# A change to a kernel

A Trainium2 kernel in Tile. Each change is traced through the code before it is run; then its result is given, and at the end why.

## The inputs

From the reference program:

~~~python
D_MODEL = 1024
BATCH = 1
SEQ = 256
DEPTH = 2
CHUNK = 64
Q_BLOCK = 128
ROPE_THETA = 10000.0
LN_EPS = 1e-5
RMS_EPS = 1e-6
DN_ALPHA = (2 * DEPTH) ** 0.25
DN_BETA = (8 * DEPTH) ** -0.25
N_MIXERS = 2
N_MLA = (DEPTH + 1) // 2
N_DSA = DEPTH // 2
MLA_HEADS = 8
MLA_NOPE = 128
MLA_ROPE = 64
MLA_V = 128
MLA_Q_RANK = 384
MLA_KV_RANK = 256
MLA_IN = MLA_Q_RANK + MLA_KV_RANK + MLA_ROPE
DSA_HEADS = 8
DSA_HEAD_DIM = D_MODEL // DSA_HEADS
IDX_HEADS = 8
IDX_DIM = 64
DSA_TOPK_MAX = 256
DSA_HD = DSA_HEADS * DSA_HEAD_DIM
DSA_IN = 3 * DSA_HD + IDX_HEADS * IDX_DIM + IDX_DIM + IDX_HEADS
PEER_HEADS = 8
PEER_NKEYS = 128
PEER_EXPERTS = PEER_NKEYS * PEER_NKEYS
PEER_QDIM = 256
PEER_TOPK = 16
PEER_TOK_BLOCK = 128
HEAD_DIM = 64
SB_HEADS = 8
MOBA_HEADS = 8
SB_WIDTH = SB_HEADS * HEAD_DIM
MOBA_WIDTH = MOBA_HEADS * HEAD_DIM
SB_Q_BLOCK = 128
MOBA_BLOCK = 256
MOBA_TOPK = 3
MOBA_Q_CHUNK = 128
ROPE_THETA_2 = 500000.0
ROPE_DIM = HEAD_DIM // 4
_drawn_inputs = setup_inputs
def setup_inputs(seed=0):
    out = dict(first_inputs(seed))
    for name, value in second_inputs(seed + 1).items():
        if name != "x":
            out[name + "_2"] = value
    return out
def setup_inputs(seed=0):
    import zlib
    import numpy as np
    out = dict(_drawn_inputs(seed))
    spreads = {}
    factors = {'mla_q_norm': 8.0, 'mla_kv_norm': 8.0}
    for name, (base, spread) in spreads.items():
        noise = np.random.default_rng([zlib.crc32(name.encode()), seed]).standard_normal(out[name].shape)
        drawn = base * np.exp(spread * noise) if base else spread * noise
        out[name] = __import__('jax').numpy.asarray(drawn.astype(out[name].dtype))
    for name, factor in factors.items():
        out[name] = (out[name] * factor).astype(out[name].dtype)
    return out
~~~

## The kernel

This version passes the check below. Parts that the changes do not touch are left out, as marked.

~~~python
import math
from contextlib import ExitStack, nullcontext
import numpy as np
import concourse.bass as bass
import concourse.tile as tile
from concourse import mybir
F32 = mybir.dt.float32
F32R = mybir.dt.float32r
BF = mybir.dt.bfloat16
F16 = mybir.dt.float16
U32 = mybir.dt.uint32
AF = mybir.ActivationFunctionType
# ... lines 13 to 16 left out
T = 256
# ... lines 18 to 24 left out
class Stream:
# ... lines 26 to 33 left out
        self.tc, self.nsplit, self.tail, self.pri = tc, nsplit, None, 0
    def _load(self, upto):
        while self.loads <= min(upto, len(self.plan) - 1):
            ap = self.plan[self.loads][1]
            r = self.raw.tile([128, 1024], F32, name="raw")
            self.last = self.nc.sync.dma_start(r[:, :ap.shape[-1]], ap)
            self.raws[self.loads] = r
            self.loads += 1
    def _split(self, upto):
        nc = self.nc
        while self.splits <= min(upto, len(self.plan) - 1):
# ... lines 45 to 49 left out
            with self.tc.high_priority(offset=self.pri):
                hi = pool.tile([128, 1024], F32R, name="whi")
                lo = pool.tile([128, 1024], F32R, name="wlo")
                nc.scalar.activation(hi[:, :w], r[:, :w], AF.Copy)
                eng = nc.gpsimd if self.plan[i][2] else nc.vector
                eng.tensor_tensor(lo[:, :w], r[:, :w], hi[:, :w].bitcast(F32), ALU.subtract)
            self.parts[i] = (hi, lo)
            self.splits += 1
            self._load(i + self.nraw)
    def group(self, keys):
# ... lines 60 to 63 left out
        return [self.parts.pop(i + j) for j in range(n)]
    def get(self, key):
# ... lines 66 to 69 left out
        return self.parts.pop(i)
FFN_OUT = {3: (0,), 4: (1, 2), 5: (3, 4), **{c: (c - 1,) for c in range(6, 19)}}
DOWN_ORDER = list(range(4, 128)) + list(range(4))
def make_plan(I, stages):
    plan = []
    def add(key, ap, pool=False, tail=False):
        plan.append((key, ap, pool, tail))
    for s in stages:
        if s == "mla":
            for k in range(8):
                add("mla_in", I["mla_in"][k], False, k > 4)
            for k in range(2):
                add("ukv_v", I["ukv_v"][k])
            add("uq_rope", I["uq_rope"][:, 0:1024])
            add("uq_rope", I["uq_rope"][:, 1024:1536])
# ... lines 85 to 95 stand in the diff
            l = int(s[4])
            for k in range(4):
                add("peer_q0", I["peer_q0"][l, k])
# ... lines 99 to 105 stand in the diff
            l = int(s[3])
            for nm in ("q_mb", "k_mb", "v_mb"):
                for k in range(4):
                    add(nm, I[nm][l, k])
            for nm in ("q_sb", "k_sb"):
                for k in range(4):
                    add(nm, I[nm][l, k])
            for k in range(4):
                add("v_sb", I["v_sb"][l, k])
            for k in range(16):
                add("gates", I["gates"][l, k])
            for k in range(8):
                add("branch", I["branch"][l, k])
            for k in range(8):
                add("w_out", I["w_out"][l, k], False, k > 3)
        elif s[:3] == "ffn":
            l = int(s[3])
            for k in range(4):
                add("ffn_in", I["ffn_in"][l, k])
            for c in range(2, 22):
                add("ffn_gate", I["ffn_gate"][l, c - 2])
                add("ffn_up", I["ffn_up"][l, c - 2])
                for k in FFN_OUT.get(c, ()):
                    add("ffn_down", I["ffn_down"][l, k])
            for c in range(18, 22):
                add("ffn_down", I["ffn_down"][l, c], False, True)
    return plan
class Build:
    def __init__(self, ctx, tc, I, out, stages):
        self.ctx, self.tc, self.nc, self.I, self.out = ctx, tc, tc.nc, I, out
        nc = tc.nc
        self.cst = ctx.enter_context(tc.tile_pool(name="cst", bufs=1))
        self.big = ctx.enter_context(tc.tile_pool(name="big", bufs=2))
        self.ps = ctx.enter_context(tc.tile_pool(name="ps", bufs=1, space=PSUM))
        self.dram = ctx.enter_context(tc.tile_pool(name="dram", bufs=1, space=DRAM))
        self.st = Stream(ctx, tc, make_plan(I, stages))
# ... lines 142 to 149 left out
        self.bg = []
    def acc(self):
        return self.ps.tile([128, 512], F32, name="acc", tag="acc", bufs=4)
    def acc4(self):
        return [[self.acc() for _ in range(2)] for _ in range(2)]
    def wk(self):
        return self.ps.tile([128, 512], F32, name="wk", tag="wk", bufs=4)
    def mmS(self, out, whi, wlo, xh, xl, nk, off=0):
        mm = self.nc.tensor.matmul
# ... lines 159 to 163 left out
    def mmM(self, outs, whi, wlo, xh, xl, cols, first, last):
        mm = self.nc.tensor.matmul
# ... lines 166 to 171 left out
    HALVES = [slice(0, 512), slice(512, 1024)]
    def proj(self, key, n, kk, cols, accs, xh, xl, each=None, head=1, tail=1):
        k, w = 0, len(cols) // kk
        while k < n:
            m = head if k == 0 else tail if k == n - tail else 1
            parts = self.st.group([key] * m)
            for a in range(2):
                outs = [accs[a][c][:, :cols[c].stop - cols[c].start] for c in range(w)]
                self.mmB([(hi, lo, xh[:, r, a * 128:a * 128 + 128], xl[:, r, a * 128:a * 128 + 128],
                           cols[j * w:j * w + w], r == 0, r == n * kk - 1)
                          for i, (hi, lo) in enumerate(parts) for j in range(kk) for r in ((k + i) * kk + j,)],
                         outs, k == 0 and head > 1)
            k += m
            if each:
                each()
    def mmB(self, jobs, outs, late):
        mm = self.nc.tensor.matmul
        if not late:
            for hi, lo, xh, xl, cols, first, last in jobs:
                if last:
                    for o, c in zip(outs, cols):
                        self.mmM([o], hi, lo, xh, xl, [c], first, last)
                else:
                    self.mmM(outs, hi, lo, xh, xl, cols, first, last)
            return
        for hi, lo, xh, xl, cols, first, last in jobs:
            for w, s in ((hi, first), (lo, False)):
                for o, c in zip(outs, cols):
                    mm(o, xh, w[:, c], start=s, stop=False)
        for hi, lo, xh, xl, cols, first, last in jobs:
            for o, c in zip(outs, cols):
                mm(o, xl, hi[:, c], start=False, stop=last)
    def split(self, pool, src, shape, nm, bufs=None):
# ... lines 205 to 207 left out
        nc.scalar.activation(hi, src, AF.Copy)
        nc.vector.tensor_tensor(lo, src, hi.bitcast(F32), ALU.subtract)
        return hi, lo
    def tick(self, n=1):
        for _ in range(n):
            while self.bg:
                try:
                    next(self.bg[0])
                    break
                except StopIteration:
                    self.bg.pop(0)
    def drain(self):
        while self.bg:
            self.tick()
    def new_xT(self):
        h = self.big.tile([128, 8, T], F32R, name="xTh", tag="big")
        l = self.big.tile([128, 8, T], F32R, name="xTl", tag="big")
        return h, l
    def load_res(self, pool):
# ... lines 227 to 244 stand in the diff
        for g in range(2):
            b = self.wk()
            for j in range(4):
                k = 4 * g + j
                nc.tensor.transpose(b[:, j * 128:j * 128 + 128], z[:, a, k * 128:k * 128 + 128], self.ident)
# ... lines 250 to 262 stand in the diff
        self.gb = self.lnp.tile([128, 2, D], F32, name="gb")
        with self.tc.issue_after(self.st.last.ins) if self.nln == 0 else nullcontext():
            for j in range(2):
                self.nc.sync.dma_start(self.gb[:, j], self.I["ln_rows"][self.nln, j:j + 1, :].to_broadcast([128, D]))
    def layernorm(self, accs, res):
        nc, ln, gb, p = self.nc, self.nln, self.gb, self.lnp
        self.nln += 1
        z = p.tile([128, 2, D], F32, name="z")
        if not self.last:
            self.xh, self.xl = self.new_xT()
        dst = None if self.last else self.dram.tile([T, D], F32, name=f"xd{ln}")
        for a in range(2):
            s6 = p.tile([128, 2, 6], F32, name="s6", bufs=2)
            mv = p.tile([128, 4], F32, name="mv", bufs=2)
            for h in range(2):
                c = self.HALVES[h]
                nc.vector.scalar_tensor_tensor(z[:, a, c], res[:, a, c], ALPHA, accs[a][h],
                                               op0=ALU.mult, op1=ALU.add)
                nc.vector.bn_stats(s6[:, h], z[:, a, c])
            nc.vector.bn_aggr(mv[:, 0:2], s6)
            nc.vector.tensor_scalar(mv[:, 2:3], mv[:, 1:2], 1e-5, None, op0=ALU.add)
            nc.gpsimd.tensor_tensor(mv[:, 3:4], mv[:, 2:3], self.mhalf, ALU.pow)
            for c in self.HALVES:
                nc.vector.scalar_tensor_tensor(z[:, a, c], z[:, a, c], mv[:, 0:1], gb[:, 0, c],
                                               op0=ALU.subtract, op1=ALU.mult)
            for c in self.HALVES:
                nc.vector.scalar_tensor_tensor(z[:, a, c], z[:, a, c], mv[:, 3:4], gb[:, 1, c],
                                               op0=ALU.mult, op1=ALU.add)
# ... lines 291 to 316 left out
    def tpose(self, dst, src, off, n):
        nc = self.nc
        for i in range(0, n, 2):
# ... lines 320 to 326 left out
            if (i // 2) % 2 == 0:
                nc.scalar.activation(o, b[:, :m * 256], AF.Copy)
            else:
                nc.vector.tensor_copy(o, b[:, :m * 256])
    def halves0(self, p, n, nm):
        e = [p.tile([128, n, T], F32, name=f"{nm}{j}") for j in range(2)]
# ... lines 333 to 335 left out
    def softmax(self, p, s, bias0, bias1, scale):
        nc = self.nc
        sm = p.tile([128, 8], F32, name="asm", bufs=3)
        P = p.tile([128, 384], F32, name="P", bufs=3)
        parts = ((bias0, 128, 0), (bias1, 256, 128))
        for j, (bias, w, o) in enumerate(parts):
            nc.vector.tensor_tensor_reduce(P[:, o:o + w], s[:, o:o + w], bias, 1.0, FLOOR, ALU.add, ALU.max, sm[:, j:j + 1])
        nc.vector.tensor_scalar(sm[:, 2:4], sm[:, 0:2], -scale, None, op0=ALU.mult)
        for j, (_, w, o) in enumerate(parts):
            nc.scalar.activation(P[:, o:o + w], P[:, o:o + w], AF.Exp, bias=sm[:, 2 + j:3 + j], scale=scale,
                                 accum_out=sm[:, 4 + j:5 + j])
        nc.vector.reciprocal(sm[:, 6:8], sm[:, 4:6])
        for j, (_, w, o) in enumerate(parts):
            nc.vector.tensor_scalar(P[:, o:o + w], P[:, o:o + w], sm[:, 6 + j:7 + j], None, op0=ALU.mult)
        return P
    def ptrans(self, p, P):
        nc = self.nc
        b = self.wk()
        for j in range(3):
            nc.tensor.transpose(b[:, j * 128:j * 128 + 128], P[:, j * 128:j * 128 + 128], self.ident)
        PT = p.tile([128, 384], F32, name="PT", bufs=2)
        nc.scalar.activation(PT, b[:, :384], AF.Copy)
        return PT
    def pv(self, PT, v, h, dv, out):
        mm = self.nc.tensor.matmul
# ... lines 361 to 370 stand in the diff
            PT[i - 1] = self.ptrans(p, P.pop(i - 1))
            if i in outs:
                self.outp(okey, [O.pop(outs[i])], outs[i], oa)
            o = self.wk()
            self.pv(PT.pop(i - 1), v, i - 1, 128, o[:, :256])
            O[i - 1] = self.split(op, o[:, :256], [128, 256], "oT")
        self.ln_begin()
        self.outp(okey, [O.pop(k) for k in range(4, 8)], 4, oa)
    def outp(self, key, ops, k, oa, n=8):
        parts = self.st.group([key] * len(ops))
        for a in range(2):
            t = slice(a * 128, a * 128 + 128)
            self.mmB([(hi, lo, oh[:, t], ol[:, t], self.HALVES, k + i == 0, k + i == n - 1)
                      for i, ((oh, ol), (hi, lo)) in enumerate(zip(ops, parts))], oa[a], False)
    def mla(self):
        nc, I, st, tc = self.nc, self.I, self.st, self.tc
        with ExitStack() as c0:
            res = self.load_res(c0.enter_context(tc.tile_pool(name="res", bufs=1)))
            st.tail = c0.enter_context(tc.tile_pool(name="tail", bufs=4, side="right"))
            c1 = ExitStack()
            p = c1.enter_context(tc.tile_pool(name="mla", bufs=1))
            mask = p.tile([128, 256], F32, name="cmask")
            nc.gpsimd.dma_start(mask, I["cmask"])
            cos = p.tile([128, 2, 64], F32, name="cos")
            sin = p.tile([128, 2, 64], F32, name="sin")
            nc.gpsimd.dma_start(cos, I["cos64"])
            nc.gpsimd.dma_start(sin, I["sin64"])
            gn = p.tile([128, 640], F32, name="gn")
# ... lines 399 to 405 stand in the diff
            junk = p.tile([128, 384], F32, name="junk", bufs=2)
            srcs = [(1, 384, 256), (0, 0, 384)]
            for a in range(2):
                sm = p.tile([128, 8], F32, name="rsm", bufs=2)
                for j, o, w in srcs:
                    nc.scalar.activation(junk[:, :w], accs[a][j][:, :w], AF.Square, accum_out=sm[:, j:j + 1])
                    nc.vector.tensor_scalar(sm[:, 2 + j:3 + j], sm[:, j:j + 1], 1.0 / w, 1e-6,
                                            op0=ALU.mult, op1=ALU.add)
                nc.gpsimd.tensor_tensor(sm[:, 4:6], sm[:, 2:4], self.mhalf.to_broadcast([128, 2]), ALU.pow)
                nc.vector.tensor_copy(h[:, a, 640:704], accs[a][1][:, 256:320])
                t = slice(a * 128, a * 128 + 128)
                for j, o, w in srcs:
                    nc.vector.scalar_tensor_tensor(h[:, a, o:o + w], accs[a][j][:, :w], sm[:, 4 + j:5 + j],
                                                   gn[:, o:o + w], op0=ALU.mult, op1=ALU.mult)
                for ks in ((3, 4), (0, 1, 2)):
                    b = self.wk()
                    for i, k in enumerate(ks):
                        nc.tensor.transpose(b[:, i * 128:i * 128 + 128], h[:, a, k * 128:k * 128 + 128], self.ident)
                    s = slice(ks[0], ks[-1] + 1)
                    bv = b[:, :len(ks) * 128].rearrange("p (k t) -> p k t", k=len(ks))
                    nc.scalar.activation(ch[:, s, t], bv, AF.Copy)
                    nc.vector.tensor_tensor(cl[:, s, t], bv, ch[:, s, t].bitcast(F32), ALU.subtract)
            va = self.acc4()
            qa = [[self.wk()] for _ in range(2)]
            def jobs(a, k0, ks, parts, cols, n):
                t = slice(a * 128, a * 128 + 128)
                return [(*w, ch[:, k, t], cl[:, k, t], c, k == k0, k == k0 + n - 1) for k, w, c in zip(ks, parts, cols)]
            v0, v1, r0 = st.group(["ukv_v", "ukv_v", "uq_rope"])
            for a in range(2):
                self.mmB(jobs(a, 3, (3, 4), (v0, v1), [self.HALVES] * 2, 2), va[a], True)
                self.mmB(jobs(a, 0, (0, 1), (r0, r0), [self.HALVES[:1], self.HALVES[1:]], 3), qa[a], True)
            r1 = st.get("uq_rope")
            for a in range(2):
                self.mmB(jobs(a, 0, (2,), (r1,), [self.HALVES[:1]], 3), qa[a], False)
            v = p.tile([128, 2, 1024], F32, name="v")
            for a in range(2):
                nc.scalar.activation(v[:, a, 0:512], va[a][0], AF.Copy)
                nc.vector.tensor_copy(v[:, a, 512:1024], va[a][1])
            qr = p.tile([128, 2, 512], F32, name="qr")
            for a in range(2):
                nc.scalar.activation(qr[:, a], qa[a][0], AF.Copy)
            kr = self.rope(p, h[:, :, 640:704], cos, sin, 1, 64, "kr")
            kr2 = p.tile([128, 2, 128], F32, name="kr2")
# ... lines 449 to 455 stand in the diff
                hi, lo = st.get("ukv_k")
                for j in range(4):
                    if j % 2 == 0:
                        b = self.wk()
                    self.mmS(b[:, (j % 2) * 256:(j % 2) * 256 + 256], hi, lo, ch[:, 3:5], cl[:, 3:5], 2, off=j * 256)
                    if j % 2:
                        nc.vector.tensor_copy(knT[:, 4 * g + j - 1:4 * g + j + 1, :].rearrange("p a t -> p (a t)"), b)
            def qnope(g):
                hi, lo = st.get("uq_nope")
                b = self.wk()
                for j in range(2):
                    self.mmS(b[:, j * 256:j * 256 + 256], hi, lo, ch, cl, 3, off=j * 384)
                nc.scalar.activation(qnT[:, 2 * g:2 * g + 2, :].rearrange("p a t -> p (a t)"), b, AF.Copy)
            def score(hd):
                b = self.wk()
                for a in range(2):
                    w = 128 * (a + 1)
                    s = b[:, a * 128:a * 128 + w]
                    q = slice(a * 128, a * 128 + 128)
                    nc.tensor.matmul(s, qnT[:, hd, q], knT[:, hd, :w], start=True, stop=False)
                    nc.tensor.matmul(s, qrT[:, hd // 2, q], krT[hd % 2][:, 0, :w], start=False, stop=True)
                return b
            knope(0)
            qnope(0)
            b = self.wk()
            for a in range(2):
                nc.tensor.transpose(b[:, a * 128:a * 128 + 128], kr2[:, a], self.ident)
            for j in range(2):
                nc.scalar.activation(krT[j][j * 64:j * 64 + 64, 0, :], b[j * 64:j * 64 + 64, :256], AF.Copy)
# ... lines 485 to 493 stand in the diff
    def dsa(self):
        nc, I, st, tc = self.nc, self.I, self.st, self.tc
        with ExitStack() as c0:
            res = self.load_res(c0.enter_context(tc.tile_pool(name="res", bufs=1)))
# ... lines 498 to 503 stand in the diff
            for w in (64, 128):
                for nm in ("cos", "sin"):
# ... lines 506 to 517 stand in the diff
            kT = p.tile([128, 8, T], F32, name="kT")
            def index(q):
                wi = q.tile([128, 2, 8], F32, name="wi")
                nc.vector.tensor_scalar(wi, hx[:, :, 576:584], (8 ** -0.5) * (64 ** -0.5), None, op0=ALU.mult)
                ki = self.rope(q, hx[:, :, 512:576], tb["cos", 64], tb["sin", 64], 1, 64, "ki")
                k2 = q.tile([128, 2, 128], F32, name="k2")
                for j in range(2):
                    nc.vector.tensor_copy(k2[:, :, j * 64:j * 64 + 64], ki)
                qi = self.rope(q, hx[:, :, 0:512], tb["cos", 64], tb["sin", 64], 8, 64, "qi")
                yield
                yield
                b = self.wk()
                for a in range(2):
                    nc.tensor.transpose(b[:, a * 128:a * 128 + 128], k2[:, a], self.ident)
                for j in range(2):
                    nc.scalar.activation(kiT[j][j * 64:j * 64 + 64, 0, :], b[j * 64:j * 64 + 64, :256], AF.Copy)
                yield
                qiT = q.tile([128, 4, T], F32, name="qiT")
                self.tpose(qiT, qi, 0, 4)
                yield
                sc = q.tile([128, 384], F32, name="sc")
                for hd in range(8):
                    b = self.wk()
# ... lines 541 to 546 left out
                    for a in range(2):
                        c = slice(a * 128, a * 128 + 128 * (a + 1))
                        if hd == 0:
                            nc.vector.tensor_scalar(sc[:, c], r[:, c], wi[:, a, hd:hd + 1], None, op0=ALU.mult)
                        else:
                            nc.vector.scalar_tensor_tensor(sc[:, c], r[:, c], wi[:, a, hd:hd + 1], sc[:, c],
                                                           op0=ALU.mult, op1=ALU.add)
                    yield
                for a in range(2):
                    c = slice(a * 128, a * 128 + 128 * (a + 1))
                    m = mask[:, 128:256] if a == 0 else mask
                    nc.vector.tensor_tensor(sc[:, c], sc[:, c], m, ALU.add)
                for r in range(8):
                    for a in range(2):
                        c = slice(a * 128, a * 128 + 128 * (a + 1))
                        m8 = q.tile([128, 8], F32, name="m8", bufs=4)
                        nc.vector.max(m8, sc[:, c])
                        nc.vector.match_replace(sc[:, c], m8, sc[:, c], FLOOR)
                    yield
                for a in range(2):
                    c = slice(a * 128, a * 128 + 128 * (a + 1))
                    nc.vector.tensor_scalar(bias[a], sc[:, c], -2e38, NEG, op0=ALU.is_gt, op1=ALU.mult)
                yield
            def rotate(q, src, dst):
                for hf in range(2):
# ... lines 572 to 578 stand in the diff
                b = self.wk()
                for a in range(2):
                    w = 128 * (a + 1)
                    nc.tensor.matmul(b[:, a * 128:a * 128 + w], qT[:, hd, a * 128:a * 128 + 128], kT[:, hd, :w],
# ... lines 583 to 621 stand in the diff
        nc, I, st, tc = self.nc, self.I, self.st, self.tc
        st.pri = PRI
        with ExitStack() as c0:
            sp = c0.enter_context(tc.tile_pool(name="pstage", bufs=1))
            AD = self.dram.tile([64, 128, 512], F32, name=f"AD{l}")
            IG = sp.tile([128, 4, T], F16, name="IG")
            c1 = ExitStack()
            rp = c1.enter_context(tc.tile_pool(name="proute", bufs=1))
            V = [rp.tile([128, 2, 8, 16], F32, name=f"V{a}") for a in range(2)]
            X = [rp.tile([128, 2, 8, 16], U32, name=f"X{a}") for a in range(2)]
            P16 = [rp.tile([128, 8, 16], U32, name=f"P{a}") for a in range(2)]
# ... lines 633 to 640 left out
            def pair(hd, ss):
                for a in range(2):
                    for side in range(2):
                        topk16(rp, V[a][:, side, hd], X[a][:, side, hd], ss[:, side, a, :], 128)
                    yield
                for a in range(2):
                    cd = rp.tile([128, 16, 16], F32, name="cand", bufs=2)
                    nc.vector.tensor_tensor(cd, V[a][:, 0, hd, :, None].to_broadcast([128, 16, 16]),
                                            V[a][:, 1, hd, None, :].to_broadcast([128, 16, 16]), ALU.add)
                    topk16(rp, best[:, a, hd], P16[a][:, hd], cd.rearrange("p a b -> p (a b)"), 256)
                    yield
            def to_hk(src, j, a):
                b = self.wk()
# ... lines 654 to 662 left out
            def select():
                e = rp.tile([128, 16, 16], F32, name="ge")
                gs = rp.tile([128, 2, 16], F32, name="gs")
                bv = best.rearrange("p a h k -> p (a h) k")
# ... lines 667 to 715 left out
            ac = [[self.acc()] for _ in range(2)]
# ... lines 717 to 739 left out
            def gates():
# ... lines 741 to 745 left out
                for t0 in range(0, T, TB):
# ... lines 747 to 754 left out
                    for q in range(TB // 4):
# ... lines 756 to 761 left out
                        bv = b.rearrange("p (t i) -> p i t", t=4)
# ... lines 763 to 792 left out
            oa = self.acc4()
# ... lines 794 to 805 left out
            for k in range(125):
                m = 4 if k == 124 else 1
                while len(ops) < m + 2 and k + len(ops) < 128:
                    ops.append(act(k + len(ops)))
                if k + 2 == 64:
                    gc.close()
                    st.tail = c0.enter_context(tc.tile_pool(name="tail", bufs=4))
                    res = self.load_res(c0.enter_context(tc.tile_pool(name="res", bufs=1)))
                    self.ln_begin()
                self.outp("peer_up", ops[:m], k, oa, n=128)
                ops = ops[m:]
                fetch(k + 8)
            st.pri = 0
            self.layernorm(oa, res)
    def mix(self, l):
        nc, I, st, tc = self.nc, self.I, self.st, self.tc
        with ExitStack() as c0:
            res = self.load_res(c0.enter_context(tc.tile_pool(name="res", bufs=1)))
            st.tail = c0.enter_context(tc.tile_pool(name="tail", bufs=4, side="right"))
            c1 = ExitStack()
            p = c1.enter_context(tc.tile_pool(name="mixo", bufs=1))
            oT = [[p.tile([128, 4, T], F32R, name=f"o{j}{x}") for x in "hl"] for j in range(2)]
            sig = p.tile([128, 16, T], F32, name="sig")
            c2 = ExitStack()
            p = c2.enter_context(tc.tile_pool(name="mix", bufs=1))
# ... lines 831 to 833 left out
            nc.sync.dma_start(smf, I["smask"])
            smask = p.tile([128, 128], BF, name="smask")
            nc.vector.tensor_copy(smask, smf)
            idb = p.tile([128, 128], BF, name="idb")
            nc.vector.tensor_copy(idb, self.ident)
            tri = p.tile([128, 2, 128], F32, name="tri")
            nc.sync.dma_start(tri, I["tri"])
            cos = p.tile([128, 2, 16], F32, name="cos")
# ... lines 842 to 848 stand in the diff
                ac = [[self.acc()] for _ in range(2)]
                self.proj(nm, 4, 2, self.HALVES, ac, self.xh, self.xl, each=lambda: self.tick(ticks), head=head)
                nc.scalar.activation(t_[:, 0], ac[0][0], AF.Copy)
                nc.vector.tensor_copy(t_[:, 1], ac[1][0])
                return t_
            def proj_S(nm, put, ticks):
                for c in range(4):
                    if c % 2 == 0:
                        b = self.acc()
                    hi, lo = st.get(nm)
                    self.mmS(b[:, (c % 2) * 256:(c % 2) * 256 + 256], hi, lo, self.xh, self.xl, 8)
                    if c % 2:
                        put(c - 1, b)
                    self.tick(ticks)
            def put_halves(e, c, b):
                for j in range(2):
                    r = slice(j * 64, j * 64 + 64)
                    o = e[j][r, c:c + 2, :].rearrange("p a t -> p (a t)")
                    if j == 0:
                        nc.scalar.activation(o, b[r, :], AF.Copy)
                    else:
                        nc.vector.tensor_copy(o, b[r, :])
            def prope(x):
# ... lines 872 to 874 left out
                for a in range(2):
# ... lines 876 to 880 left out
                    nc.vector.tensor_tensor(v[:, a, :, 0:16], t1[:, a], t2[:, a], ALU.add)
# ... lines 882 to 884 left out
            def moba():
                qT = p.tile([128, 4, T], F32, name="mqT")
                self.tpose(qT, q_mb, 0, 4)
                yield
                for i in range(0, 4, 2):
                    b = self.wk()
# ... lines 891 to 895 left out
                yield
                P, PT = {}, {}
                for i in range(10):
                    if i < 8:
                        b = self.wk()
# ... lines 901 to 904 left out
                        P[i] = self.softmax(p, b, cmask[:, 128:256], cmask, 0.125)
                    if 1 <= i < 9:
                        PT[i - 1] = self.ptrans(p, P.pop(i - 1))
                    yield
                    if 2 <= i:
                        h = i - 2
                        if h % 2 == 0:
                            o = self.wk()
                        self.pv(PT.pop(h), v_mb, h, 64, o[(h % 2) * 64:(h % 2) * 64 + 64, :256])
                        if h % 2:
                            put_o(1, h // 2, o)
                    yield
            def stick():
                mm = nc.tensor.matmul
                S, Z, W = {}, {}, {}
# ... lines 920 to 945 stand in the diff
                        if h % 2 == 0:
                            o = self.wk()
                        self.pv(W.pop(h), v_sb, h, 64, o[(h % 2) * 64:(h % 2) * 64 + 64, :256])
                        if h % 2:
                            put_o(0, h // 2, o)
                    yield
            self.bg = []
            q_mb = proj_M("q_mb", 0, 3)
# ... lines 954 to 957 left out
            self.bg.append(moba())
            q_sb = p.tile([128, 4, T], F32, name="q_sb")
            proj_S("q_sb", lambda c, b: nc.scalar.activation(q_sb[:, c:c + 2, :].rearrange("p a t -> p (a t)"), b,
                                                             AF.Copy, scale=0.125), 2)
            proj_S("k_sb", lambda c, b: put_halves(kz["ksb"], c, b), 2)
            v_sb = proj_M("v_sb", 2)
            self.bg.append(stick())
            for c in range(16):
                if c % 2 == 0:
                    b = self.acc()
                hi, lo = st.get("gates")
                self.mmS(b[:, (c % 2) * 256:(c % 2) * 256 + 256], hi, lo, self.xh, self.xl, 8)
                if c % 2:
                    nc.scalar.activation(sig[:, c - 1:c + 1, :].rearrange("p a t -> p (a t)"), b, AF.Copy)
                self.tick(2)
            self.drain()
            c2.close()
            for j in range(4):
                nc.scalar.activation(sig[:, j::4, :], sig[:, j::4, :], AF.Sigmoid)
            oa = self.acc4()
            mg = []
            mp = c0.enter_context(tc.tile_pool(name="mixg", bufs=1, side="right"))
# ... lines 980 to 995 left out
    def ffn(self, l):
        nc, I, st, tc = self.nc, self.I, self.st, self.tc
        with ExitStack() as c0:
            p = c0.enter_context(tc.tile_pool(name="ffn", bufs=2))
            res = self.load_res(p)
            st.tail = c0.enter_context(tc.tile_pool(name="tail", bufs=4, side="right"))
            hs = []
            ac = [[self.acc()] for _ in range(2)]
            self.proj("ffn_in", 4, 2, self.HALVES, ac, self.xh, self.xl, head=3)
            h0 = p.tile([128, 2, 256], F32, name="h0")
            s0 = p.tile([128, 2, 256], F32, name="s0")
            for a in range(2):
                nc.scalar.activation(s0[:, a], ac[a][0][:, 0:256], AF.Silu)
                nc.vector.tensor_tensor(h0[:, a], ac[a][0][:, 256:512], s0[:, a], ALU.mult)
            oa = self.acc4()
            for c in range(2, 22):
                b = self.wk()
                for j, nm in enumerate(("ffn_gate", "ffn_up")):
                    self.mmS(b[:, j * 256:j * 256 + 256], *st.get(nm), self.xh, self.xl, 8)
                if c == 2:
                    bt = self.wk()
# ... lines 1017 to 1020 left out
                    for j in range(2):
                        hs.append(self.split(p, bt[:, j * 256:j * 256 + 256], [128, T], "hf", bufs=5))
                s = p.tile([128, T], F32, name="silu")
                nc.scalar.activation(s, b[:, 0:256], AF.Silu)
                h = p.tile([128, T], F32, name="hf")
                nc.vector.tensor_tensor(h, b[:, 256:512], s, ALU.mult)
                hs.append(self.split(p, h, [128, T], "hf", bufs=5))
                for k in FFN_OUT.get(c, ()):
                    self.outp("ffn_down", [hs.pop(0)], k, oa, n=22)
            self.ln_begin()
            self.outp("ffn_down", hs, 18, oa, n=22)
# ... lines 1032 to 1044 stand in the diff
def prepare(inp):
    A = {}
    f = lambda n: np.ascontiguousarray(inp[n], dtype=inp[n].dtype)
    cc = np.ascontiguousarray
    def S(w):
        k, n = w.shape
        return w.reshape(k // 128, 128, n // 128, 128).transpose(2, 1, 0, 3).reshape(n // 128, 128, k)
    def M(w):
        return w.reshape(w.shape[0] // 128, 128, w.shape[1])
# ... lines 1054 to 1057 left out
    A["xT"] = cc(inp["x"][0].T.reshape(8, 128, T).transpose(1, 0, 2))
    A["mla_in"] = cc(M(inp["mla_w_in"][0]))
    uq, ukv = inp["mla_w_uq"][0], inp["mla_w_ukv"][0]
    A["uq_rope"] = cc(uq[:, :, 128:].reshape(3, 128, 512).transpose(1, 0, 2).reshape(128, 1536))
    A["uq_nope"] = cc(S(uq[:, :, :128].reshape(384, 1024)).reshape(4, 2, 128, 384).transpose(0, 2, 1, 3).reshape(4, 128, 768))
    A["ukv_k"] = cc(S(ukv[:, :, :128].reshape(256, 1024)).reshape(2, 4, 128, 256).transpose(0, 2, 1, 3).reshape(2, 128, 1024))
    A["ukv_v"] = cc(M(ukv[:, :, 128:].reshape(256, 1024)))
    A["mla_o"] = cc(M(inp["mla_w_o"][0]))
    A["mla_norm"] = cc(np.concatenate([inp["mla_q_norm"][0], inp["mla_kv_norm"][0]])[None])
    w = inp["dsa_w_in"][0]
    A["dsa_idx"] = cc(M(w[:, 3072:]))
    A["dsa_qkv"] = cc(np.stack([M512(w[:, c * 512:c * 512 + 512]) for c in range(6)]))
    A["dsa_o"] = cc(M(inp["dsa_w_o"][0]))
    A["peer_q0"] = cc(np.stack([M512(inp["peer_w_q"][l][:, :512]) for l in range(2)]))
    A["peer_q"] = cc(np.stack([S(inp["peer_w_q"][l][:, 512:]) for l in range(2)]))
    A["peer_keys"] = cc(inp["peer_sub_keys"].transpose(0, 4, 2, 1, 3))
    A["peer_down"] = cc(inp["peer_w_down"].reshape(2, 128, 128, 8, 128).transpose(0, 1, 4, 3, 2).reshape(2, 128, 128, 1024))
# ... lines 1075 to 1107 left out
    tri = np.zeros((128, 2, 128), np.float32)
# ... lines 1109 to 1118 left out
def body(tc, I, out, stages=STAGES):
    with ExitStack() as ctx:
        Build(ctx, tc, I, out, stages).run(stages)
def kernel(**inputs):
# ... lines 1123 to 1126 left out
    I = {k: nc.dram_tensor(f"in_{k}", v.shape, mybir.dt.from_np(v.dtype), kind="ExternalInput").ap()
# ... lines 1128 to 1133 left out
~~~

## The check

Each version is built for the chip and then run in the instruction-level simulator with its race detector on. The run must end, and the outputs must be finite and agree with the reference within bounds. A version can fail by a data race, a semaphore race, a deadlock, NaN or inf, wrong values, a read of memory that it has not written, or a refusal by the build. The simulator fills memory that was never written with NaN and refuses most reads of bytes that still belong to an earlier tile. Tile gives a tile its slot at its first write; tiles of one tag take their slots in the order in which the code first writes them, while other ready work may be reordered; a deadlock over slots is found when the kernel is built.

## Change 1, to the kernel above

~~~diff
--- before.py
+++ after.py
@@ -85,11 +85,11 @@
             for key, i in MLA_ORDER:
                 add(key, I[key][i], False, key == "mla_o" and i > 3)
         elif s == "dsa":
-            for k in range(8):
-                add("dsa_idx", I["dsa_idx"][k])
             for c in range(6):
                 for k in range(4):
                     add("dsa_qkv", I["dsa_qkv"][c, k])
+                for k in range(8 if c == 0 else 0):
+                    add("dsa_idx", I["dsa_idx"][k])
             for k in range(8):
                 add("dsa_o", I["dsa_o"][k], False, k > 3)
         elif s[:4] == "peer":
@@ -99,7 +99,7 @@
             for k in range(12):
                 add("peer_q", I["peer_q"][l, k])
             for i, k in enumerate(DOWN_ORDER):
-                add("peer_down", I["peer_down"][l, k], i % 4 == 3)
+                add("peer_down", I["peer_down"][l, k], i % (2 if i < 40 else 4) == 1)
             for k in range(128):
                 add("peer_up", I["peer_up"][l, k], False, k > 123)
         elif s[:3] == "mix":
@@ -227,18 +227,21 @@
         r = pool.tile([128, 2, D], F32, name="xres")
         self.nc.gpsimd.dma_start(r, self.xd.rearrange("(a p) d -> p a d", p=128))
         return r
-    def start_x(self):
-        nc = self.nc
-        with self.tc.tile_pool(name="x0", bufs=1) as p:
-            f = p.tile([128, 8, T], F32, name="x0")
-            self.xh, self.xl = self.new_xT()
-            for k in range(0, 8, 2):
-                nc.sync.dma_start(f[:, k:k + 2], self.I["xT"][:, k:k + 2])
-                self.st._load(k // 2)
-            for k in range(8):
-                nc.scalar.activation(self.xh[:, k], f[:, k], AF.Copy)
-                nc.vector.tensor_tensor(self.xl[:, k], f[:, k], self.xh[:, k].bitcast(F32), ALU.subtract)
+    def start_x(self, n):
+        f = self.x0c.enter_context(self.tc.tile_pool(name="x0", bufs=1)).tile([128, 8, T], F32, name="x0")
+        self.xh, self.xl = self.new_xT()
+        self.x0 = f
+        for k in range(0, 8, 2):
+            self.nc.sync.dma_start(f[:, k:k + 2], self.I["xT"][:, k:k + 2])
+            self.st._load(k // 2)
+        for k in range(n):
+            self.xsplit(k)
         self.xd = self.I["x"]
+    def xsplit(self, k):
+        if k < 8:
+            h = self.xh[:, k]
+            self.last_act = self.nc.scalar.activation(h, self.x0[:, k], AF.Copy)
+            self.nc.vector.tensor_tensor(self.xl[:, k], self.x0[:, k], h.bitcast(F32), ALU.subtract)
     def to_T(self, p, z, a):
         nc = self.nc
         t = slice(a * 128, a * 128 + 128)
@@ -250,13 +253,16 @@
             s = slice(4 * g, 4 * g + 4)
             bv = b.rearrange("p (k t) -> p k t", k=4)
             h, l = self.xh[:, s, t], self.xl[:, s, t]
-            nc.scalar.activation(h, bv, AF.Copy)
+            self.last_act = nc.scalar.activation(h, bv, AF.Copy)
             if a == 0:
                 f = p.tile([128, 4, 128], F32, name="fT", bufs=2)
                 nc.scalar.activation(f, bv, AF.Copy)
                 nc.gpsimd.tensor_tensor(l, f, h.bitcast(F32), ALU.subtract)
             else:
                 nc.vector.tensor_tensor(l, bv, h.bitcast(F32), ALU.subtract)
+    def exp_table(self):
+        with self.tc.issue_after(self.last_act.ins):
+            self.nc.scalar.preload_act_table_set("natural_log_exp_and_others")
     def ln_begin(self):
         self.lnc = ExitStack()
         self.lnp = self.lnc.enter_context(self.tc.tile_pool(name="ln", bufs=1, side="right"))
@@ -361,10 +367,10 @@
         c = slice(h * dv, h * dv + dv)
         mm(out, v[:, 0, c], PT[:, 0:256], start=True, stop=False)
         mm(out[:, 128:256], v[:, 1, c], PT[:, 256:384], start=False, stop=True)
-    def attend(self, p, op, first, score, bias0, bias1, scale, v, okey, oa, outs, extra={}):
-        P, PT, O = {0: first}, {}, {}
+    def attend(self, p, op, P, score, bias0, bias1, scale, v, okey, oa, outs, extra={}):
+        PT, O = {}, {}
         for i in range(1, 9):
-            if i < 8:
+            if i < 8 and i not in P:
                 P[i] = self.softmax(p, score(i), bias0, bias1, scale)
             if i in extra:
                 extra[i]()
@@ -399,7 +405,10 @@
             nc.gpsimd.dma_start(gn, I["mla_norm"].to_broadcast([128, 640]))
             krT = self.halves0(p, 1, "krT")
             accs = self.acc4()
-            self.proj("mla_in", 8, 1, [slice(0, 384), slice(384, 704)], accs, self.xh, self.xl, tail=3)
+            nx = iter(range(2, 8))
+            def each():
+                self.xsplit(next(nx, 8))
+            self.proj("mla_in", 8, 1, [slice(0, 384), slice(384, 704)], accs, self.xh, self.xl, each=each, tail=3)
             h = p.tile([128, 2, 704], F32, name="h")
             ch = p.tile([128, 5, T], F32R, name="ch")
             cl = p.tile([128, 5, T], F32R, name="cl")
@@ -449,7 +458,7 @@
             for j in range(2):
                 nc.vector.tensor_copy(kr2[:, :, j * 64:j * 64 + 64], kr)
             qr = self.rope(p, qr, cos, sin, 8, 64, "qrr")
-            knT = p.tile([128, 8, T], F32, name="knT")
+            knT = self.x0
             qnT = p.tile([128, 8, T], F32, name="qnT")
             qrT = p.tile([128, 4, T], F32, name="qrT")
             def knope(g):
@@ -485,9 +494,9 @@
             self.tpose(qrT, qr, 0, 4)
             oa = self.acc4()
             with tc.tile_pool(name="mlao", bufs=5) as op:
-                first = self.softmax(p, score(0), mask[:, 128:256], mask, 192 ** -0.5)
+                P = {0: self.softmax(p, score(0), mask[:, 128:256], mask, 192 ** -0.5)}
                 qnope(1)
-                self.attend(p, op, first, score, mask[:, 128:256], mask, 192 ** -0.5, v, "mla_o", oa, {3: 0, 5: 1, 6: 2, 7: 3},
+                self.attend(p, op, P, score, mask[:, 128:256], mask, 192 ** -0.5, v, "mla_o", oa, {3: 0, 5: 1, 6: 2, 7: 3},
                             {1: lambda: knope(1), 2: lambda: qnope(2), 4: lambda: qnope(3)})
             c1.close()
             self.layernorm(oa, res)
@@ -498,6 +507,7 @@
             st.tail = c0.enter_context(tc.tile_pool(name="tail", bufs=4, side="right"))
             c1 = ExitStack()
             p = c1.enter_context(tc.tile_pool(name="dsa", bufs=1))
+            self.exp_table()
             mask = p.tile([128, 256], F32, name="cmask")
             nc.sync.dma_start(mask, I["cmask"])
             tb = {}
@@ -506,12 +516,7 @@
                     tb[nm, w] = p.tile([128, 2, w], F32, name=f"{nm}{w}")
                     nc.sync.dma_start(tb[nm, w], I[f"{nm}{w}"])
             kiT = self.halves0(p, 1, "kiT")
-            accs = self.acc4()
-            self.proj("dsa_idx", 8, 1, [slice(0, 292), slice(292, 584)], accs, self.xh, self.xl, head=3)
             hx = p.tile([128, 2, 584], F32, name="hx")
-            for a in range(2):
-                nc.scalar.activation(hx[:, a, 0:292], accs[a][0][:, :292], AF.Copy)
-                nc.vector.tensor_copy(hx[:, a, 292:584], accs[a][1][:, :292])
             bias = [p.tile([128, 128], F32, name="bias0"), p.tile([128, 256], F32, name="bias1")]
             qkv = [p.tile([128, 2, 1024], F32, name=f"qkv{j}") for j in range(3)]
             qT = p.tile([128, 8, T], F32, name="qT")
@@ -572,7 +577,6 @@
                     c = slice(hf * 512, hf * 512 + 512)
                     r = self.rope(q, src[:, :, c], tb["cos", 128], tb["sin", 128], 4, 128, "rr")
                     yield
-                    yield
                     self.tpose(dst[:, 4 * hf:4 * hf + 4], r, 0, 4)
                     yield
             def score(hd):
@@ -583,39 +587,46 @@
                                      start=True, stop=True)
                 return b
             def begin():
-                first.append(self.softmax(p, score(0), bias[0], bias[1], 128 ** -0.5))
-                yield
-            first = []
+                for i in range(2):
+                    P[i] = self.softmax(p, score(i), bias[0], bias[1], 128 ** -0.5)
+                    yield
+            P = {}
             with tc.tile_pool(name="drope", bufs=2) as qr, tc.tile_pool(name="didx", bufs=1) as qi:
-                self.bg = [index(qi)]
+                self.bg = []
                 more = iter([])
                 for c in range(6):
                     ac = [[self.acc()] for _ in range(2)]
                     def each():
-                        self.tick()
-                        if next(more, 1) and c == 5 and not first and not self.bg:
+                        self.tick(2 if c < 4 else 1)
+                        if next(more, 1) and c == 5 and not P and not self.bg:
                             self.bg = [begin()]
-                    self.proj("dsa_qkv", 4, 2, self.HALVES, ac, self.xh, self.xl, each=each)
+                    self.proj("dsa_qkv", 4, 2, self.HALVES, ac, self.xh, self.xl, each=each, head=3 if c == 0 else 1)
                     for a in range(2):
                         o = qkv[c // 2][:, a, (c % 2) * 512:(c % 2) * 512 + 512]
                         if a == 0:
                             nc.scalar.activation(o, ac[a][0], AF.Copy)
                         else:
                             nc.vector.tensor_copy(o, ac[a][0])
+                    if c == 0:
+                        accs = self.acc4()
+                        self.proj("dsa_idx", 8, 1, [slice(0, 292), slice(292, 584)], accs, self.xh, self.xl)
+                        for a in range(2):
+                            nc.scalar.activation(hx[:, a, 0:292], accs[a][0][:, :292], AF.Copy)
+                            nc.vector.tensor_copy(hx[:, a, 292:584], accs[a][1][:, :292])
+                        self.bg = [index(qi)]
                     if c in (1, 3):
                         for _ in more:
                             pass
                         more = rotate(qr, qkv[c // 2], (qT, kT)[c // 2])
                 for _ in more:
                     pass
+                if not P:
+                    self.bg.append(begin())
                 self.drain()
-                if not first:
-                    for _ in begin():
-                        pass
             v = qkv[2]
             oa = self.acc4()
             with tc.tile_pool(name="dsao", bufs=5) as op:
-                self.attend(p, op, first[0], score, bias[0], bias[1], 128 ** -0.5, v, "dsa_o", oa, {2: 0, 4: 1, 5: 2, 7: 3})
+                self.attend(p, op, P, score, bias[0], bias[1], 128 ** -0.5, v, "dsa_o", oa, {2: 0, 4: 1, 5: 2, 7: 3})
             c1.close()
             self.layernorm(oa, res)
     def peer(self, l):
@@ -842,7 +853,7 @@
             sin = p.tile([128, 2, 16], F32, name="sin")
             nc.sync.dma_start(cos, I["cos16"])
             nc.sync.dma_start(sin, I["sin16"])
-            nc.scalar.preload_act_table_set("natural_log_exp_and_others")
+            self.exp_table()
             kz = {n: self.halves0(p, 4, n) for n in ("kmb", "ksb")}
             def proj_M(nm, ticks, head=1):
                 t_ = p.tile([128, 2, 512], F32, name=nm)
@@ -920,26 +931,29 @@
                 for i in range(10):
                     if i < 8:
                         kk, q = kz["ksb"][i % 2], q_sb
-                        z, z2 = self.wk(), self.wk()
-                        for t, end in ((z, True), (z2, False)):
-                            mm(t[:, 0:256], kk[:, i // 2, 0:128], q[:, i // 2, :], start=True, stop=False)
-                            mm(t[:, 256:384], kk[:, i // 2, 128:256], q[:, i // 2, 128:256], start=False, stop=False)
-                            mm(t[:, 0:128], idb, smask, start=False, stop=False)
-                            mm(t[:, 256:384], idb, smask, start=False, stop=end)
+                        z = self.wk()
+                        mm(z[:, 0:256], kk[:, i // 2, 0:128], q[:, i // 2, :], start=True, stop=False)
+                        mm(z[:, 256:384], kk[:, i // 2, 128:256], q[:, i // 2, 128:256], start=False, stop=False)
+                        mm(z[:, 0:128], idb, smask, start=False, stop=False)
+                        mm(z[:, 256:384], idb, smask, start=False, stop=True)
                         e = p.tile([128, 384], F32, name="sbe", bufs=2)
                         nc.scalar.activation(e, z[:, :384], AF.Abs)
                         nc.scalar.activation(e, e, AF.Exp, scale=-1.0)
                         nc.scalar.activation(e, e, AF.Ln, bias=1.0)
                         s = p.tile([128, 384], F32, name="sbs", bufs=2)
                         nc.vector.scalar_tensor_tensor(s, z[:, :384], 0.0, e, op0=ALU.max, op1=ALU.add)
-                        S[i], Z[i] = s, z2
+                        zc = p.tile([128, 384], F32, name="sbz", bufs=2)
+                        nc.scalar.activation(zc, z[:, :384], AF.Copy)
+                        S[i], Z[i] = s, zc
                     yield
                     if 1 <= i < 9:
-                        s, z2 = S.pop(i - 1), Z.pop(i - 1)
-                        mm(z2[:, :384], tri[:, 0], s, start=False, stop=False)
-                        mm(z2[:, 128:256], tri[:, 1], s[:, 256:384], start=False, stop=True)
+                        s, z = S.pop(i - 1), Z.pop(i - 1)
+                        c = self.wk()
+                        mm(c[:, :384], tri[:, 0], s, start=True, stop=False)
+                        mm(c[:, 128:256], tri[:, 1], s[:, 256:384], start=False, stop=True)
                         w = p.tile([128, 384], F32, name="sbw", bufs=3)
-                        nc.scalar.activation(w, z2[:, :384], AF.Exp)
+                        nc.vector.tensor_tensor(w, c[:, :384], z, ALU.add)
+                        nc.scalar.activation(w, w, AF.Exp)
                         W[i - 1] = w
                     if 2 <= i:
                         h = i - 2
@@ -1032,13 +1046,15 @@
             self.layernorm(oa, res)
     def run(self, stages):
         self.nln = STAGES.index(stages[0])
-        self.start_x()
+        self.x0c = ExitStack()
+        self.start_x(2 if stages[0] == "mla" else 8)
         for i, s in enumerate(stages):
             self.last = i == len(stages) - 1
             if s in ("mla", "dsa"):
                 getattr(self, s)()
             else:
                 getattr(self, s[:-1])(int(s[-1]))
+            self.x0c.close()
 MLA_ORDER = [("ukv_k", 0), ("uq_nope", 0), ("uq_nope", 1), ("ukv_k", 1), ("uq_nope", 2), ("mla_o", 0), ("uq_nope", 3)]
 MLA_ORDER += [("mla_o", i) for i in range(1, 8)]
 STAGES = ["mla", "peer0", "dsa", "peer1", "mix0", "ffn0", "mix1", "ffn1"]
~~~

### Trace

1. Hunks in order.
- Plan, dsa: the four `dsa_qkv` entries of c = 0 now come before the eight `dsa_idx` entries.
- Plan, peer: the pool flag of `peer_down` becomes `i % (2 if i < 40 else 4) == 1`, which picks the engine for `lo`.
- `start_x(n)`: x0 is held in `self.x0c`; only n of the 8 slices of xTh/xTl are split. `xsplit(k)` does one slice.
- `to_T`: `self.last_act` is recorded. `exp_table` preloads an ACT table behind it.
- `attend` takes a dict P and skips softmaxes already done.
- mla: `proj` gets `each`, which calls `xsplit(next(nx, 8))` with nx over 2..7. `knT = self.x0` replaces an 8 KiB tile. P becomes a dict.
- dsa: the table preload is added, the index projection moves after c = 0, one yield goes from `rotate`, `begin` does two heads, and ticks become 2 for c < 4.
- mix: `exp_table` replaces the bare preload. `stick` drops z2, adds SBUF copy `sbz` [128, 384] with 2 bufs, and takes a new `wk` bank c.
- `run`: `start_x(2)` for mla, otherwise 8; `x0c.close()` after each stage.

2. Plan against consumption in dsa. The plan gives qkv c0 ×4, idx ×8, qkv c1... The code runs `proj("dsa_qkv", 4, ..., head=3 if c == 0 else 1)`: groups k = 0 (m = 3) and k = 3 (m = 1), four entries. Then `proj("dsa_idx", 8, ...)` with head = tail = 1 takes eight single entries. The two orders agree.

3. Peer flags. For i < 40, odd i go to gpsimd (20 slices); after that i % 4 == 1. The instruction is `eng.tensor_tensor(lo, r, hi..., subtract)` on SBUF operands, the Trainium skill bars GpSimd from PSUM, and the kernel before the change already ran this subtract on gpsimd for i % 4 == 3. It is legal on either engine.

4. `start_x(2)` in mla. `for k in range(n): self.xsplit(k)` writes xh and xl slices 0 and 1 only. All of x0 is loaded by four DMAs of two slices, so `f` is complete. Slices 2..7 have to come from `each`. Question: does each slice arrive before the projection reads it?

5. Running `proj("mla_in", 8, 1, ..., each=each, tail=3)` by hand. Here n = 8, kk = 1, head = 1, and `m = head if k == 0 else tail if k == n - tail else 1`, with `each()` placed after the mmB calls and after `k += m`.
- k = 0: m = 1, r = 0, reads slice 0 (written). Then `each` writes slice 2.
- k = 1: m = 1, reads slice 1. Then slice 3.
- k = 2: reads slice 2. Then slice 4.
- k = 3: reads slice 3. Then slice 5.
- k = 4: reads slice 4. Then slice 6.
- k = 5: k == n - tail = 5, so m = 3. The jobs have i = 0, 1, 2 and r = 5, 6, 7, reading `xh[:, r, ...]` for slices 5, 6 and 7. Only slices 0..6 have been written.
- After that group `each` calls `xsplit(7)`, too late.

6. Is slice 7 written by anyone else first? `new_xT` only calls `self.big.tile(...)`. `start_x` stops at k = 1. `to_T` writes xh in a layernorm, which follows the mla projection. `proj` and `mmB` are printed whole, and `late` is False here since k = 5. `mmM(outs, hi, lo, xh, xl, cols, first, last)` for r = 5 and 6, then the r = 7 job with last = True, receives slice 7 of both xh and xl. Nothing printed fills it earlier.

7. Could scheduling rescue it? Dependencies follow the order in which the code issues accesses. The matmuls on slice 7 precede its `activation` and `tensor_tensor` writes, so the edge formed is write-after-read: the split waits for the matmuls. The read therefore comes first on every schedule. It is no race, since that edge orders the pair.

8. What those bytes hold. xTh and xTl are the first tiles of the "big" pool, taken at the very start of the run with no earlier user among the printed lines. The 1 KiB of slice 7 per partition was never written, so the simulator has its NaN fill there. Were that read not refused, the matmul would carry it into all four accumulators.

9. Remaining mla change: `knT = self.x0`. x0 is [128, 8, 256] F32, the same shape. knope writes come after every `xsplit` in code order, including slice 7, so Tile orders them as write-after-read on one tile. The pool is opened before mla's pools and closed after the stage, hence properly nested. A repeated `close()` on an emptied ExitStack does nothing. This closes.

10. dsa background. `index` yields 2 + 1 + 1 + 8 + 8 + 1 = 21 times; c = 1..3 give 3 × 4 × 2 = 24 ticks, so the bias tiles are finished before c = 4. With `self.bg = []` during c = 0, `tick` falls through its inner `while`. hx is filled before `self.bg = [index(qi)]`. `rotate` for kT now has 4 yields, used up by the four `each` calls of c = 4. At c = 5 the first `each` gets 1 from `next(more, 1)` and starts `begin`, after kT is complete. The two heads hold 2 of the 3 "P" buffers. `attend` at i = 1 makes no new P and transposes P[0]; i = 2 takes the third buffer. No slot cycle appears.

11. acc slots in dsa: `ac` (2 banks) is evacuated before `accs` is written through, and `acc4` then cycles over the 4 slots with its third and fourth tiles reusing the `ac` slots, whose readers are already issued. This closes.

12. `stick`. `mm(c[:, :384], tri[:, 0], s, start=True, stop=False)` sets the written bits over all 384 columns, and the second matmul adds to columns 128..255. The old code relied on z2 already holding the logits; now z is copied to `sbz` and added by `tensor_tensor(w, c[:, :384], z, ALU.add)`, one PSUM and one SBUF input, which is legal. `sbz` of head i is read at step i+1, before head i+2 needs the slot. For i = 1 to 7 its z and c take two `wk` banks per step, as the old code did at its z pair. The growth is 3 KiB; mix has left-out tiles, so its total cannot be formed.

13. `exp_table`: `last_act` is set by `xsplit` or `to_T` before dsa or mix begins, and both instructions are on ScalarE. This closes.

14. Weighing. Everything except step 5 and the space of mix in step 12 closes. The slice-7 fault is met in the first stage, is certain on every schedule, and begins as a matmul reading bytes of xTh/xTl that nothing has written; any NaN further on is its consequence. `xsplit` runs one slice ahead of single-slice groups, but the tail group of three needs 5, 6 and 7 at once. The forecast is a failure by reading never-written memory, with a NaN report as the closest alternative name for the same event.

Verdict before the run: it reads memory that it has not written, or goes out of bounds (chance of passing: 3 in 100).

### Result

The version read memory that it had not written, or went out of bounds.

~~~text
RuntimeError: Attempt to read data for sbuf tensor xTh_82 (id: 10) accessed memory that's uninitialized
~~~

## Trying a fix

Step 5 found this fault. The message names `xTh_82` (id: 10): slice 7, read by the tail group of three before `xsplit(7)`. A repair must write slice 7 by the `each` after k = 4, so the splitting needs one more slice of lead.

~~~diff
--- before.py
+++ after.py
@@ -406,5 +406,5 @@
             krT = self.halves0(p, 1, "krT")
             accs = self.acc4()
-            nx = iter(range(2, 8))
+            nx = iter(range(3, 8))
             def each():
                 self.xsplit(next(nx, 8))
@@ -1048,5 +1048,5 @@
         self.nln = STAGES.index(stages[0])
         self.x0c = ExitStack()
-        self.start_x(2 if stages[0] == "mla" else 8)
+        self.start_x(3 if stages[0] == "mla" else 8)
         for i, s in enumerate(stages):
             self.last = i == len(stages) - 1
~~~

With slices 0 to 2 split at the start, the calls of `each` after k = 0 to 4 write slices 3 to 7, so the group at k = 5 finds 5, 6 and 7 filled. The sixth call passes 8 and does nothing. No tile, slot or byte is added. The remaining risk is a later fault that the early stop hid. Chance of passing: 88 in 100.

The patched version passed the check.

The pass confirms that one more slice split ahead lets the group of three read written bytes; the patched version was not run on a chip. It is a cure that gives up a little: slice 2 is now split before the projection begins, and slices 3 to 7 stay interleaved. The try's "names `xTh_82` (id: 10): slice 7" needs care: the message gives no slice; 7 comes from the code. Its "must" is too strict as well: by the printed code, `tail=1`, or two slices split in one callback, would also have written each slice before its first read. No run tested the other hunks alone.

## Why change 1 failed

The rule comes from the code and the message: a slice must be written before the first matmul that reads it, and the simulator refuses such a matmul's read of unwritten SBUF bytes. Before the change, `start_x` split all eight slices before any stage began.

A chip would be harmed too (not run): by the same code order the matmul would use whatever bytes lie in slice 7, leaving one eighth of the contraction wrong.

The trace in hindsight. Step 5 decided it, and steps 6 and 7 closed the two escapes, another writer and reordering. Recounts hold: in the failing version six `each` calls write slices 2 to 7; `index` yields 21 times against 24 ticks; `sbz` adds 384 × 4 × 2 = 3072 bytes; slice 7 is 256 × 4 = 1024 bytes. The patched version keeps `knT = self.x0`, the dsa reorder and the new `stick`, so the run raised no fault in what steps 9 to 13 examined, for the simulator only. Step 6 relied on `mmM`, whose body is left out; step 12 left the space of mix untotalled, and the build has since accepted it.

To carry over. When a producer is spread over per-group callbacks, run the group sizes by hand and check that every slice of each group, and above all of an enlarged one such as the last here (`tail=3`), is written before that group starts, by an earlier callback or by the code ahead of the loop.
